# A change to a kernel

A Trainium2 kernel in raw Bass. Each change is traced through the code before it is run; then its result is given, and at the end why.

## The inputs

From the reference program:

~~~python
D_MODEL = 1024
BATCH = 1
SEQ = 512
DEPTH = 1
ATT_PATTERNS = ((128, 1), (512, 4), (2048, 16))
ATT_GROUPS = len(ATT_PATTERNS)
ATT_HEADS = 8
ATT_HEAD_DIM = 64
ATT_WIDTH = ATT_HEADS * ATT_HEAD_DIM
ATT_BLOCK = 128
RWKV_WIDTH = D_MODEL
RWKV_HEAD_DIM = 64
RWKV_HEADS = RWKV_WIDTH // RWKV_HEAD_DIM
DECAY_LORA = 64
AAA_LORA = 64
GATE_LORA = 160
D_FF = 2816
CONV_WIDTH = 3
N_BRANCHES = 2
ATT_IN = ATT_GROUPS * 3 * ATT_WIDTH
RWKV_IN = 3 * RWKV_WIDTH + DECAY_LORA + AAA_LORA + GATE_LORA
GATE_IN = N_BRANCHES * D_MODEL
N_IN = ATT_IN + RWKV_IN + GATE_IN
RMS_EPS = 1e-6
GN_EPS = 64e-5
CHUNK = 64
Q_BLOCK = 128
MLA_HEADS = 8
MLA_NOPE = 64
MLA_ROPE = 32
MLA_QK = MLA_NOPE + MLA_ROPE
MLA_V = 64
Q_LORA = 256
KV_LORA = 128
ROPE_BASE = 10000.0
CA_HEADS = 8
CA_HEAD_DIM = 64
LEFT_CHUNKS = 8
BAND = (LEFT_CHUNKS + 1) * CHUNK
MAX_REL = 256
MLA_WIDTH = MLA_HEADS * MLA_V
CA_WIDTH = CA_HEADS * CA_HEAD_DIM
N_GROUPS = 4
EXPERTS_PER_GROUP = 8
TOP_K = 2
EXPERT_FF = 256
def setup_inputs(seed=0):
    out = dict(first_inputs(seed))
    for name, value in second_inputs(seed + 1).items():
        if name != "x":
            out[name + "_2"] = value
    return out
def setup_inputs(seed=0):
    import zlib
    import numpy as np
    out = dict(_drawn_inputs(seed))
    spreads = {}
    factors = {'norm1_w': 2.967,
     'b_gate': 4.536,
     'w2': 7.34,
     'a0': 4.233,
     'k_k': 4.53,
     'k_a': 3.9,
     'lnx_w': 4.505,
     'lnx_b': 7.19,
     'conv_b': 3.769,
     'g_mix_2': 4.79,
     'g_q_2': 8.0,
     'g_kv_2': 8.0,
     'b_rg_2': 18.691,
     'b_re_2': 17.972,
     'g_final_2': 7.793,
     'g_ffn_2': 5.404}
    for name, (base, spread) in spreads.items():
        noise = np.random.default_rng([zlib.crc32(name.encode()), seed]).standard_normal(out[name].shape)
        drawn = base * np.exp(spread * noise) if base else spread * noise
        out[name] = __import__('jax').numpy.asarray(drawn.astype(out[name].dtype))
    for name, factor in factors.items():
        out[name] = (out[name] * factor).astype(out[name].dtype)
    return out
~~~

## The kernel

This version passes the check below. Parts that the changes do not touch are left out, as marked.

~~~python
from contextlib import ExitStack
import numpy as np
import concourse.bass as bass
from concourse import mybir
F32 = mybir.dt.float32
F32R = mybir.dt.float32r
I32 = mybir.dt.int32
ACT = mybir.ActivationFunctionType
ALU = mybir.AluOpType
AX = mybir.AxisListType
P = 128
T = 512
D = 1024
KT = D // P
R = 4
SLOT = 2048
EPS = 1e-6
GN_EPS = 64e-5
KAPPA = float(np.exp(-0.5))
# ... lines 20 to 23 left out
SLOTS = 64
# ... lines 25 to 34 left out
def shape_constants():
    p = np.arange(P)[:, None]
    parts = []
    at = {}
    def add(name, a):
        at[name] = (sum(x.shape[1] for x in parts), a.shape[1])
        parts.append(np.ascontiguousarray(a, dtype=np.float32))
    add("ident", (p == np.arange(P)[None, :]))
# ... lines 43 to 52 left out
    add("restart", np.broadcast_to((np.arange(T) % C != 0)[None, :], (P, T)))
# ... lines 54 to 56 left out
    add("rank", np.broadcast_to(8.0 - np.arange(8)[None, :], (P, 8)))
# ... lines 58 to 65 left out
    add("slots", np.broadcast_to(np.arange(SLOTS)[None, :], (P, SLOTS)))
    add("rows", np.broadcast_to(SLOTS * np.arange(32)[None, :], (P, 32)))
    return np.concatenate(parts, axis=1), at
# ... lines 69 to 99 left out
    engine = JOBS[i][2]
# ... lines 101 to 103 left out
        self.eng, self.sem, self.n, self.off = eng, sem, 0, 0
# ... lines 105 to 108 left out
    def done(self, ins):
        self.eng.wait_ge(self.sem, self(ins))
def build(nc, a, stop=99):
    with ExitStack() as ctx:
        offset_of = {}
        def sb(name, shape, dt=F32):
            offset_of[name] = -(-nc.sbuf_base // 32) * 32
            return ctx.enter_context(nc.sbuf_tensor(name, shape, dt))
        def sem(name):
            return ctx.enter_context(nc.semaphore(name))
# ... lines 119 to 124 left out
        arena = sb("arena", [P, 37888])
        ps = ctx.enter_context(nc.psum_tensor("ps", [P, 8, 512], F32))
        def area(at, *dims):
            n = int(np.prod(dims))
            v = arena[:, at:at + n]
            if len(dims) == 1:
                return v
            if len(dims) == 2:
                return v.rearrange("p (a b) -> p a b", b=dims[1])
            return v.rearrange("p (a b c) -> p a b c", b=dims[1], c=dims[2])
# ... lines 135 to 139 left out
        ident, ones, headones, eye64 = cst("ident"), cst("ones"), cst("headones"), cst("eye64")
        ACC = area(36608, 5, 256)
        ADA_TILE = [area(at, 4, 256) for at in (32512, 33536)]
        x_in = area(20480, KT, T)
        FIRST_ON_PE = FIRST["lora"]
# ... lines 145 to 168 left out
        def rounded(name, at, *shape):
            return nc.alloc_sbuf_tensor_at(name, [P, *shape], F32R, offset=at)
        H_HIGH = rounded("h_high", offset_of["arena"] + 19456 * 4, KT, T)
        H1_HIGH = rounded("h1_high", offset_of["arena"] + 24320 * 4, KT, T)
        W1_HIGH = rounded("w1_high", offset_of["arena"] + 20224 * 4, 2, SLOT)
        H_LOW = rounded("h_low", offset_of["hT"], KT, T)
        W_HIGH = rounded("w_high", offset_of["arena"] + 23552 * 4, 2, SLOT)
        WO_HIGH = rounded("w_o_high", offset_of["arena"] + 4096 * 4, 2, SLOT)
        MERGED_HIGH = rounded("merged_one_high", offset_of["arena"] + 8192 * 4, KT, T)
        MERGED_LOW = rounded("merged_one_low", offset_of["arena"] + 28416 * 4, KT, T)
        HID_HIGH = rounded("hid_high", offset_of["arena"] + 4096 * 4, FT, T)
        HID_LOW = (rounded("hid_low_first", offset_of["arena"] + 15360 * 4, 2, T),
                   rounded("hid_low_rest", offset_of["arena"] + 27648 * 4, FT - 2, T))
        W_LOW = rounded("w_low", offset_of["ring"], R, SLOT)
# ... lines 183 to 191 left out
        PROBT2 = [[area(at, T) for at in (30720, 35328)], [area(at, T) for at in (35840, 36352)]]
# ... lines 193 to 200 left out
        OUT_W_HIGH = ([rounded(f"w_small_{i}", offset_of["arena"] + (13824 + i * 1024) * 4, SLOT // 2)[:, :] for i in range(2)]
                      + [rounded(f"w_large_{i}", offset_of["arena"] + (16896 + i * SLOT) * 4, SLOT)[:, :] for i in range(2)])
        OA_HIGH = [rounded(f"oa_high_{k}", offset_of["arena"] + at * 4, T)[:, :] for k, at in enumerate((12800, 13312, 15872, 16384))]
        OA_LOW = rounded("oa_low", offset_of["arena"] + 31232 * 4, 4, T)
        OB_HIGH, OB_LOW = [rounded("ob_" + n, offset_of["arena"] + at * 4, 4, T) for n, at in (("high", 25088), ("low", 33280))]
        H3_HIGH = rounded("h3_high", offset_of["arena"] + 20992 * 4, KT, T)
        M2_HIGH, M2_LOW = [rounded("merged2_" + n, offset_of["arena"] + at * 4, KT, T) for n, at in (("high", 27136), ("low", 6656))]
# ... lines 208 to 214 left out
            size = SLOT // 2 if i < 4 or (i < 12 and i % 2 == 1) else SLOT
            high = OUT_W_HIGH[i % 2 + (2 if i >= 4 else 0)]
            return m, high[:, 0:size], ring[:, m % R, 0:size], W_LOW[:, m % R, 0:size]
        H4_HIGH, H4_LOW = [rounded("h4_" + n, offset_of["arena"] + at * 4, KT, T) for n, at in (("high", 6656), ("low", 10752))]
        IN2_W_HIGH = [rounded(f"in2_w_high_{i}", offset_of["arena"] + at * 4, SLOT)[:, :] for i, at in enumerate((18944, 20992, 14848, 28672))]
        def in2_weight(i):
            m = FIRST["in2"] + i
            size = SLOT // 2 if i == 2 else SLOT
            return m, IN2_W_HIGH[i if i < 2 else 2 + i % 2][:, 0:size], ring[:, m % R, 0:size], W_LOW[:, m % R, 0:size]
# ... lines 224 to 233 stand in the diff
        RL, LOGITS = area(12672, 4, 36), area(8192, T)
        rt_ = [area(12832 + 160 * i, 160) for i in range(12)]
        C2S = small[:, 88:96]
        mod2 = small[:, 96:144]
        rt_e = area(14880, 20)
# ... lines 239 to 245 stand in the diff
        GY, GX = area(16384, 8, D), area(24576, 4, D)
        EXPERT_W = [ring[:, (FIRST["moe"] + i) % R, :] for i in range(R)] + [area(28672 + i * SLOT, SLOT) for i in range(2)]
        SECOND_W = [area(at + i * SLOT, SLOT) for at, count in ((16384, 4), (32768, 2)) for i in range(count)]
        EPSC, GNC, ZERO, ONE, ZSINK = [small[:, i:i + 1] for i in range(5)]
        EPS_SQUARED = small[:, 16:17]
        WEIGHED = small[:, 80:88]
        SQUARES = area(16896, 4, T)
        RSTD_F = area(34304, T)
        NM, DEN = [small[:, at:at + 4].rearrange("p (a b) -> p a b", b=2) for at in (6, 10)]
# ... lines 255 to 289 left out
        ADDED_AT = {1: 0, 2: KT - 1, 4: 3 * (KT - 1)}
        SQUARED_AT = {0: 0, 1: KT, 2: 2 * KT, 4: 4 * KT, 5: 5 * KT}
        norm_scaled, norm_applied = sem("norm_scaled"), sem("norm_applied")
        SCALED_AT, APPLIED_AT = {1: 0, 3: 8, 4: 16}, {1: 0, 3: 8, 2: 16, 4: 24}
        h_high, w_high, w_low = [sem(n) for n in ("h_high_made", "weights_high_made", "weights_low_made")]
        h1_high, h1_low, w_split, w1_high = [sem(n) for n in ("h1_high_made", "h1_low_made", "weights_split", "weights_cast")]
        convd, silud, hidd = sem("conv_scaled"), sem("silu_ready"), sem("hidden_ready")
        silu_c, got_bias, got_pos, got_router = sem("silu_c"), sem("got_bias"), sem("got_positions"), sem("got_router")
        bias_row, bias_out = sem("bias_row"), sem("bias_out")
# ... lines 299 to 305 stand in the diff
        gu_done, down_made, placed, gathered, xe_ready, silu_m, mhid = [sem(n) for n in (
            "gate_up_done", "down_made", "placed", "gathered", "tokens_ready", "moe_silu", "moe_hidden")]
        expert_full = [sem("expert_" + n) for n in ("gate_even", "gate_odd", "up_even", "up_odd", "down_even", "down_odd")]
        second_full = [sem("second_" + n) for n in ("gate_even", "gate_odd", "up_even", "up_odd", "down_even", "down_odd")]
        hid_turned, hid_ready = sem("moe_hidden_turned"), sem("moe_hidden_ready")
        copied = {"A": sem("result_by_act"), "D": sem("result_by_dve")}
        y_stored = [sem("results_stored_even"), sem("results_stored_odd")]
        fetched = [sem(f"fetched{i}") for i in range(4)]
        mixed = [sem(f"mixed_{i}") for i in range(4)]
# ... lines 315 to 318 left out
        HALVES = {"lora": (0, 3), "rkv": (0, 24), "rw_out": (8, 8), "qk": (12, 12), "v": (6, 6),
# ... lines 320 to 323 left out
        for ph, _k in PHASES:
            BEFORE[ph] = {"A": na, "D": nd}
            x_, y_ = HALVES.get(ph, (0, 0))
            na, nd = na + x_, nd + y_
# ... lines 328 to 335 left out
        def bc(v, n):
            return v.unsqueeze(2).broadcast_to([v.shape[0], v.shape[1], n])
        def rep(v, n):
            return v.unsqueeze(1).broadcast_to([v.shape[0], n, v.shape[1]])
# ... lines 340 to 343 left out
        def rep2(v):
            return v.unsqueeze(1).unsqueeze(1).broadcast_to([P, 2, 4, C])
# ... lines 346 to 350 left out
        def parts1(pair, i):
            qt, hp = pair
# ... lines 353 to 362 left out
            for g, e, bank, at in ((0, 0, 4, 0), (1, 1, 1, 0), (0, 1, 4, 256), (1, 0, 0, 0), (2, 1, 3, 0), (2, 0, 2, 0)):
# ... lines 364 to 366 left out
                scores.append((e, g, q_, k_, ps[:, bank, at:at + n_[g]], offs[g], maskl[g]))
            return {"scores": scores, "ahead": 1, "bank_read": (3, 2, 3, 4, 5, 6), "tiles": len(vals[0]), "values": vals, "scale": 0.125}
        def parts_mla(pair, i):
            qt, hp = pair
# ... lines 371 to 375 left out
        def parts_band(pair, i):
            qt, hp = pair
# ... lines 378 to 389 left out
        def _(sp):
# ... lines 391 to 414 left out
            def load_ada(step):
                for i in ADA_STEPS[step]:
# ... lines 417 to 419 left out
                    rows = a[name].rearrange("(k p) c -> p k c", p=P)[:, i % 2 * 4:i % 2 * 4 + 4]
                    sp.dma_start(ADA_TILE[i % 2], rows[:, :, j * 256:j * 256 + 256]).then_inc(ada_full[i % 2], 16)
# ... lines 422 to 438 left out
            for step in range(20):
                if step in (0, 6, 12, 16):
                    load(wcols(a["w_rwkv_out"], (0, 6, 12, 16).index(step) * 256))
                load_ada(step)
# ... lines 443 to 467 left out
            with sp.Fori(0, 5) as i:
                for j in range(R):
                    m = first + j
                    sp.wait_ge(half_done, i * (2 * R) + (2 * (m - R) + 2))
                    up_load(m, bass.ds(i * (R * P) + j * P, P))
            for j in range(20, 22):
                m = first + j
                sp.wait_ge(half_done, 2 * (m - R) + 2)
                up_load(m, bass.ds(j * P, P))
# ... lines 477 to 512 left out
            for part, w, c_ in PARTS:
                for e in range(2):
                    sp.wait_ge(half_done, 2 * (n[0] - R) + 2 * min(2 * part + e, R - 1) + 2)
                    expert_load(EXPERT_W[2 * part + e], w, c_, bass.ds(e, 1), expert_full[2 * part + e])
            for part, w, c_ in PARTS:
                for e in range(2):
                    expert_load(SECOND_W[2 * part + e], w, c_, bass.ds(2 + e, 1), second_full[2 * part + e])
            for part, w, c_ in PARTS:
                sp.wait_ge(*((gu_done, 3), (gu_done, 4), (down_made, 2))[part])
                for e in range(2):
                    expert_load(EXPERT_W[2 * part + e], w, c_, bass.ds(4 + e, 1), expert_full[2 * part + e])
            for part, w, c_ in PARTS:
                sp.wait_ge(*((gu_done, 7), (gu_done, 8), (down_made, 4))[part])
                for e in range(2):
                    expert_load(EXPERT_W[2 * part + e], w, c_, bass.ds(6 + e, 1), expert_full[2 * part + e])
            sp.wait_ge(rounds_ready, 1)
            rounds = sp.value_load(NRD[0:1, 0:1].bitcast(I32), min_val=1, max_val=T // SLOTS)
            with sp.Fori(2, rounds * 8) as q:
                quad = sp.snap(q % 8, min_val=0, max_val=7)
                for j in range(2):
                    pair = q * 2 + j
                    for part, w, c_ in PARTS:
                        sp.wait_ge(*((gu_done, pair * 2 + 1), (gu_done, pair * 2 + 2), (down_made, pair + 1))[part])
                        for e in range(2):
                            expert_load(EXPERT_W[2 * part + e], w, c_, bass.ds(quad * 4 + (2 * j + e), 1), expert_full[2 * part + e])
# ... lines 538 to 543 left out
        def _(pe):
# ... lines 545 to 591 left out
            for i in range(len(FIRST_W)):
                pe.wait_ge(first_summed, i + 1)
                for hf in range(2):
                    at = 2 * (FIRST_ON_PE + i) + hf
                    mm = pe.matmul(ps[:, 7, at:at + 1], FIRST_SUM[:, i, hf * P:hf * P + P], ones[:, 0:1], start=True, stop=True)
# ... lines 597 to 756 left out
            def columns_of(step):
                for i in ADA_STEPS[step] if step >= 0 else ():
# ... lines 759 to 779 left out
            def out_half(w, hf, bank, pieces, first_piece):
                wl, wh = w
                n_ = len(pieces)
                for k, (_, high, low) in enumerate(pieces):
                    pe.wait_ge(piece_low, first_piece + k + 1)
                    for i_, (w_, x_) in enumerate(((wl, high), (wh, low), (wh, high))):
                        mm = pe.matmul(ps[:, bank, :], w_[:, k, hf * P:hf * P + P], x_,
# ... lines 787 to 806 left out
            def split_half(wl, wh, hf, bank):
                for k in range(KT):
                    for i_, (w_, x_) in enumerate(((wl, H1_HIGH), (wh, H_LOW), (wh, H1_HIGH))):
                        mm = pe.matmul(ps[:, bank, :], w_[:, k, hf * P:hf * P + P], x_[:, k, :],
# ... lines 811 to 820 left out
            def token_major(phase, count):
                drain_psum(pe, phase)
                for t in range(count):
                    wl, wh = split_slot()
                    for hf in range(2):
                        hh = 2 * t + hf
                        alternate(phase, hh)
                        for tt in range(2):
                            tok = (2 * hf + tt) * P
                            for k in range(KT):
                                for i_, (w_, x_) in enumerate(((wh, H_LOW), (wl, H1_HIGH), (wh, H1_HIGH))):
                                    mm = pe.matmul(ps[:, hh % 4, tt * 256:tt * 256 + 256], x_[:, k, tok:tok + P],
# ... lines 833 to 861 left out
            def attend(u0, parts_of, prob, probT, gates_beside=0):
                def scores(i):
                    pt = parts_of(pairs[i], i)
                    for x, (e, g, q_, k_, out, at, mask) in enumerate(pt["scores"]):
# ... lines 866 to 870 left out
                def turn(i):
                    n_ = parts_of(pairs[i], i)["tiles"]
                    for e in range(2):
                        pe.wait_ge(probbed, 2 * (u0 + i) + e + 1)
                        for t_ in range(n_):
# ... lines 876 to 880 left out
                            mm = pe.transpose(ps[:, 5 + g % 2, t_ % 4 * P:t_ % 4 * P + P],
                                              prob[i % 2][e][:, t_ * P:t_ * P + P], ident)
# ... lines 883 to 921 left out
            for t in range(4):
                m = slot()
                for hf in range(2):
# ... lines 925 to 930 left out
                    for k in range(KT):
                        if hh == 0:
                            pe.wait_ge(merged_low, k + 1)
                        for i_, (w_, x_) in enumerate(((wl, MERGED_HIGH), (wh, MERGED_LOW), (wh, MERGED_HIGH))):
                            mm = pe.matmul(ps[:, hh % 4, :], w_[:, k, hf * P:hf * P + P], x_[:, k, :],
# ... lines 936 to 940 left out
            def up_slot(m, fv, hbase):
                pe.wait_ge(w_low, fv)
                for g in range(2):
# ... lines 944 to 947 left out
                    for k in range(KT):
                        if m == first and g == 0:
                            applied(1, k)
                        for i_, (w_, x_) in enumerate(((wl, H_HIGH), (wh, H_LOW), (wh, H_HIGH))):
                            mm = pe.matmul(ps[:, (2 * (m - first) + g) % 4, :], w_[:, k, :], x_[:, k, :],
# ... lines 953 to 957 left out
            with pe.Fori(0, 5) as i:
# ... lines 959 to 962 left out
            for mm_ in range(4):
                for part, kts in enumerate((8, 8, 6)):
# ... lines 965 to 969 left out
                    for hf in range(2):
# ... lines 971 to 975 left out
                        for k in range(kts):
# ... lines 977 to 980 left out
                            for i_, (w_, x_) in enumerate(((wl, HID_HIGH[:, kt, :]), (wh, x_low), (wh, HID_HIGH[:, kt, :]))):
                                mm = pe.matmul(ps[:, hh % 4, :], w_[:, k, hf * P:hf * P + P], x_,
# ... lines 983 to 996 left out
            for t in range(7):
                wl, wh = in2_slot(t)
                for hf in range(1 if t == 2 else 2):
                    alternate("in2", o)
                    for k in range(KT):
                        if o == 0:
                            applied(3, k)
                        for i_, (w_, x_) in enumerate(((wl, H4_HIGH), (wh, H4_LOW), (wh, H4_HIGH))):
                            mm = pe.matmul(ps[:, o % 4, :], w_[:, k, hf * P:hf * P + P], x_[:, k, :],
# ... lines 1006 to 1008 left out
            for t in range(7, 9):
                wl, wh = in2_slot(t)
                for hf in range(2):
                    alternate("in2", o)
                    for tt in range(2):
                        tok = (2 * hf + tt) * P
                        for k in range(KT):
                            for i_, (w_, x_) in enumerate(((wh, H4_LOW), (wl, H4_HIGH), (wh, H4_HIGH))):
                                mm = pe.matmul(ps[:, o % 4, tt * 256:tt * 256 + 256], x_[:, k, tok:tok + P], w_[:, k, :],
# ... lines 1018 to 1095 left out
            for g in range(8):
# ... lines 1097 to 1099 left out
                for k in range(4):
                    mm = pe.transpose(ps[:, 4 + g % 2, k * P:k * P + P], hT[:, g % 2 * 4 + k, tt * P:tt * P + P], ident)
                mm.then_inc(h2_made, 1)
                if g == 1:
                    pe.wait_ge(logits_copied, 1)
                    for t_ in range(4):
                        mm = pe.transpose(ps[:, 7, t_ * 36:t_ * 36 + 36], LOGITS[0:36, t_ * P:t_ * P + P], ident[0:36, 0:36])
                    mm.then_inc(logits_turned, 1)
            pe.wait_ge(selected, 1)
            for tt in range(4):
                for t_ in range(tt + 1):
                    mm = pe.matmul(ps[:, 6, tt * 32:tt * 32 + 32], BEF if t_ == tt else ones, SEL[:, t_, :],
                                   start=(t_ == 0), stop=(t_ == tt))
            mm.then_inc(ranked, 1)
            for t_ in range(4):
                mm = pe.matmul(ps[:, 3, 0:32], ones, SEL[:, t_, :], start=(t_ == 0), stop=(t_ == 3))
            mm.then_inc(counted, 1)
# ... lines 1117 to 1160 stand in the diff
                for e in range(2):
                    pe.wait_ge(full_[4 + e], loaded)
                for c in range(2):
                    for f in range(2):
                        for e in range(2):
                            w = weights[4 + e].rearrange("p (k c) -> p k c", c=D)
# ... lines 1167 to 1177 stand in the diff
                    mm = pe.transpose(ps[:, MIX_BANK[k], tt * P:tt * P + P], GX[:, tt, k * P:k * P + P], ident)
                    if tt == 3:
                        mm.then_inc(mix_turned, 1)
            pe.wait_ge(freed["D"], BEFORE["moe"]["D"] + 1)
            norm_sum(5)
        @block.scalar
        def _(act):
            lg = Link(act, logged)
            act.wait_ge(got_const, 32)
            def norm_square(k, ready, value):
                act.wait_ge(ready, value)
# ... lines 1189 to 1211 left out
            for i, (dst, rows) in enumerate(((LOW, P), (GLO, P), (GLO2, 32))):
                act.wait_ge(half_done, 2 * FIRST["lora"] + (1, 2, 4)[i])
                act.activation(dst[0:rows], ps[0:rows, i, :], ACT.Identity,
                               scale=OMU[0:rows, 24 + i:25 + i], bias=ZERO[0:rows]).then_inc(scaled, 1)
# ... lines 1216 to 1221 left out
            act.activation(ZSINK, ZERO, ACT.Copy).then_inc(lora_ready, 1)
# ... lines 1223 to 1227 left out
            def empty_copied(q, name, dst):
                for g in range(2):
                    made_wait(q, name, g)
                    act.activation(dst(g), pair_bank(name, g), ACT.Copy).then_inc(emptA, 1)
            for q in range(4):
# ... lines 1233 to 1272 left out
                for g in range(2):
                    made_wait(q, "h", g)
                    act.activation(ST[:, 4 * g:4 * g + 4, 2 * q:2 * q + 2, :].rearrange("p c s k -> p s c k"),
                                   chunks2(pair_bank("h", g)), ACT.Copy).then_inc(emptA, 1)
# ... lines 1277 to 1310 left out
            for k in range(KT):
                act.activation(H1_HIGH[:, k, :], hT[:, k, :], ACT.Copy).then_inc(h1_high, 1)
            def cast_weights(i):
# ... lines 1314 to 1319 left out
                act.activation(W1_HIGH[:, m % 2, :], ring[:, m % R, :], ACT.Copy).then_inc(w1_high, 1)
# ... lines 1321 to 1325 left out
            for i in range(12):
                act.wait_ge(half_done, 2 * FIRST["qk"] + 2 * i + 1)
                act.activation(QK[:, 2 * i, :], ps[:, 2 * i % 4, :], ACT.Copy).then_inc(freed["A"], 1)
                cast_weights(i + 2)
            for i in range(6):
                act.wait_ge(half_done, 2 * FIRST["v"] + 2 * i + 1)
                act.activation(VT[:, 0:2, i * 256:i * 256 + 256], ps[:, 2 * i % 4, :].rearrange("p (a b) -> p a b", b=256),
                               ACT.Copy).then_inc(freed["A"], 1)
# ... lines 1334 to 1343 left out
            def lat_gate_copy():
# ... lines 1345 to 1347 left out
                act.activation(LAT_GATE[i], ps[:, 4, :], ACT.Copy).then_inc(freed["A"], 1)
            def out_weight_high(i):
                if i >= 16:
                    return
                m, high, full_, _ = out_weight(i)
# ... lines 1353 to 1355 left out
                act.activation(high, full_, ACT.Copy).then_inc(out_w_high, 1)
            def high_piece(piece):
                act.activation(piece[1], piece[0], ACT.Copy).then_inc(piece_high, 1)
            def attend(u0, parts_of, prob, probT, gates_beside=False, split_beside=False):
# ... lines 1360 to 1366 left out
                def copies(i, e):
# ... lines 1368 to 1371 left out
                    for t_ in range(0, n_, 4):
# ... lines 1373 to 1376 left out
                        act.activation(probT[i % 2][e][:, t_ * P:(t_ + k) * P], ps[:, 5 + g % 2, 0:k * P],
                                       ACT.Copy).then_inc(turnedS, 1)
# ... lines 1379 to 1395 left out
            def wo_cast(t):
# ... lines 1397 to 1402 left out
                act.activation(WO_HIGH[:, t % 2, :], ring[:, m % R, :], ACT.Copy).then_inc(wo_high, 1)
            act.wait_ge(outed, 16)
            for i in range(8):
                act.wait_ge(freed["D"], BEFORE["at_out"]["D"] + i + 1)
                act.activation(MERGED_HIGH[:, i, :], merged[:, i, :], ACT.Copy).then_inc(merged_high, 1)
# ... lines 1408 to 1410 left out
            def weights_high(j, i=0):
                m = up_first + j
                act.wait_ge(full[m % R], full_value(m) + 32 * i)
                act.activation(W_HIGH[:, j % 2, :], ring[:, m % R, :], ACT.Copy).then_inc(w_high, 1)
            def down_weights_high(d):
# ... lines 1416 to 1419 left out
                act.activation(W_HIGH[:, d % 2, 0:size], ring[:, m % R, 0:size], ACT.Copy).then_inc(w_high, 1)
# ... lines 1421 to 1428 left out
            for k in range(KT + 1):
# ... lines 1430 to 1433 left out
                if k >= 1:
                    act.wait_ge(logged, h_value[k - 1])
                    act.activation(H_HIGH[:, k - 1, :], hT[:, k - 1, :], ACT.Copy).then_inc(h_high, 1)
# ... lines 1437 to 1449 left out
            def up_col(tap, g, jj, cb):
                base = (COL_AT["conv_w"] + tap * 44 if tap < 3 else COL_AT["conv_b"]) + g * FT
                i = cb(jj)
                return cols[:, base + i:base + i + 1] if isinstance(i, int) else cols[:, bass.ds(i + base, 1)]
# ... lines 1454 to 1458 left out
            with act.Fori(0, 4) as i:
# ... lines 1460 to 1475 left out
            def in2_weight_high(i):
                if i >= 9:
                    return
                m, high, full_, _ = in2_weight(i)
# ... lines 1480 to 1482 left out
                act.activation(high, full_, ACT.Copy).then_inc(in2_w_high, 1)
# ... lines 1484 to 1497 left out
            for k in range(KT + 1):
# ... lines 1499 to 1502 left out
                if k >= 1:
                    act.wait_ge(logged, h_value[k - 1])
                    act.activation(H4_HIGH[:, k - 1, :], hT[:, k - 1, :], ACT.Copy).then_inc(h4_high, 1)
# ... lines 1506 to 1510 left out
            def psum_out(phase, o, dst, src, v):
                act.wait_ge(half_done, 2 * FIRST[phase] + v)
                act.activation(dst, src, ACT.Copy).then_inc(freed["A"], 1)
# ... lines 1514 to 1578 left out
            for g in range(8):
                act.wait_ge(h2_made, g + 1)
                act.activation(H2T[:, g // 2, g % 2 * 512:g % 2 * 512 + 512], ps[:, 4 + g % 2, :], ACT.Copy).then_inc(h2_ready, 1)
            act.wait_ge(h2_ready, 8)
            for hf in range(2):
                for tt in range(4):
                    act.activation(H2_HIGH[:, tt, hf * 512:hf * 512 + 512], H2T[:, tt, hf * 512:hf * 512 + 512],
                                   ACT.Copy).then_inc(h2_high, 1)
            act.activation(SINK[:, 0:1], ZERO, ACT.Copy).then_inc(copied["A"], 1)
            for b in range(2):
                act.activation(SINK[:, 2 + b:3 + b], ZERO, ACT.Copy).then_inc(y_stored[b], 16)
# ... lines 1590 to 1623 stand in the diff
                norm_square(k, freed["D"], BEFORE["moe"]["D"] + k + 1)
            norm_root(5)
        @block.gpsimd
        def _(pool):
            if stop < 1:
                return
            for q in range(4):
                for li, b in enumerate(LEVELS):
                    for g in range(2):
                        if li == 0:
# ... lines 1634 to 1641 left out
            def weights_low(j, value):
                pool.wait_ge(w_high, value)
# ... lines 1644 to 1647 left out
            with pool.Fori(0, 5) as i:
# ... lines 1649 to 1663 left out
            pool.tensor_copy(BROW[0:8, 0:255], BROW[0:8, 255:256].broadcast_to([8, 255])).then_inc(pool_link, 1)
            pool.wait_ge(pool_link, 1)
            pool.dma_start(a["bias_scratch"][:, 0:16, :], BROW[0:8, :].unsqueeze(1).broadcast_to([8, 16, 640])).then_inc(bias_out, 16)
            pool.wait_ge(bias_out, 16)
            for i in range(8):
                pool.dma_start(BT[16 * i:16 * i + 16], bass.AP(a["bias_scratch"].tensor, 127 - 16 * i, [[639, 16], [P * 640, 8], [1, T]])).then_inc(got_bias, 16)
# ... lines 1670 to 1678 left out
            rounds = pool.value_load(NRD[0:1, 0:1].bitcast(I32), min_val=1, max_val=T // SLOTS)
            with pool.Fori(0, rounds) as r:
                pool.wait_ge(indexed, r + 1)
                for b in range(2):
                    pool.wait_ge(y_stored[b], r * 128 + 144)
                pool.tensor_tensor(SINK[:, 10:11], ZERO, ZERO, ALU.add).then_inc(round_held, 1)
                for tt in range(4):
                    for w in range(2):
                        pool.indirect_dma_start(GY[:, 2 * tt + w, :], None, a["y_scratch"],
                                                bass.IndirectOffsetOnAxis(ap=IDX[:, 2 * tt + w:2 * tt + w + 1], axis=0)).then_inc(fetched[tt], 16)
                pool.wait_ge(round_held, r + 1)
        @block.vector
        def _(dve):
            lk = Link(dve, dve_link)
            tt, ts, stt = dve.tensor_tensor, dve.tensor_scalar, dve.scalar_tensor_tensor
# ... lines 1694 to 1701 left out
            lk.done(ts(OMU, col("mu", 0, 27), -1.0, 1.0, ALU.mult, ALU.add))
            ts(OKA, col("k_a", 0, 8), -1.0, 1.0, ALU.mult, ALU.add).then_inc(consts_made, 1)
            def add_rows(j, w, c, first):
                if first and j >= 5:
                    dve.wait_ge(columned, j - 4)
                for k in range(len(c)):
                    if first and k == 0:
                        ins = ts(ACC[:, j % 5, :], w[:, 0, :], c[0], None, ALU.mult)
# ... lines 1710 to 1713 left out
            def ada_rest(step):
                for i in ADA_STEPS[step]:
# ... lines 1716 to 1722 left out
            def gain(m, which, w):
                lk.done(ts(GAIN, m[:, which * 24 + 8:which * 24 + 16], 1.0, None, ALU.add))
# ... lines 1725 to 1729 left out
            for i, w in enumerate(FIRST_W):
                dve.wait_ge(first_full[i], 16)
                lk.done(ts(FIRST_SUM[:, i, :], w[:, 0, :], col("c", 0), None, ALU.mult))
# ... lines 1733 to 1745 left out
            def shift(dst, bank, mu, rows=P):
# ... lines 1747 to 1749 left out
                stt(dst[0:rows, 1:T], ps[0:rows, bank, 0:T - 1], mu[0:rows], dst[0:rows, 1:T],
                    ALU.mult, ALU.add).then_inc(freed["D"], 1)
            for i, (dst, rows) in enumerate(((LOW, P), (GLO, P), (GLO2, 32))):
                shift(dst, i, col("mu", 24 + i), rows)
# ... lines 1754 to 1770 left out
            for q in range(4):
# ... lines 1772 to 1781 left out
                for s in range(2):
# ... lines 1783 to 1785 left out
                    lk.done(ts(t_[9], t_[1], col("k_k", 2 * q + s), None, ALU.mult))
                    tt(t_[10], t_[9], t_[9], ALU.mult).then_inc(chan, 1)
                for s in range(2):
                    made_wait(q, "ssq", s)
                    ts(tmp[s][10], ps[:, job_bank("ssq", s), :], 1e-24, None, ALU.max).then_inc(emptD, 1)
                    add_previous(2 + s)
                for s in range(2):
# ... lines 1793 to 1796 left out
                    lk.done(ts(t_[10], t_[4], col("k_a", j), OKA[:, j:j + 1], ALU.mult, ALU.add))
# ... lines 1798 to 1905 left out
            def out_weight_low(i):
                if i >= 16:
                    return
                _, high, full_, low = out_weight(i)
                dve.wait_ge(out_w_high, i + 1)
                tt(low, full_, high.bitcast(F32), ALU.subtract).then_inc(out_w_low, 1)
# ... lines 1912 to 1916 left out
            def attend(u0, parts_of, prob, OT, split_beside=False):
                def peaks(i):
# ... lines 1919 to 1922 left out
                    for x, (e, g, _, _, out, at, mask) in enumerate(pt["scores"]):
                        dve.wait_ge(scored, SCORED[u] + pt["bank_read"][x])
                        dve.tensor_tensor_reduce(out=prob[i % 2][e][:, at:at + mask.shape[1]], in0=out, in1=mask,
# ... lines 1926 to 1932 left out
                    ts(NM[:, i % 2, :], peak, -pt["scale"], None, ALU.mult).then_inc(peaked, 1)
                def denominators(i):
                    dve.wait_ge(probbed, 2 * (u0 + i) + 2)
                    lk.done(dve.reciprocal(RD, DEN[:, i % 2, :]))
                    tt(DIAG, rep(ident, 2), bc(RD, P), ALU.mult).then_inc(diag_made, 1)
# ... lines 1938 to 1988 left out
            def in2_weight_low(i):
                if i >= 9:
                    return
                _, high, full_, low = in2_weight(i)
                dve.wait_ge(in2_w_high, i + 1)
                tt(low, full_, high.bitcast(F32), ALU.subtract).then_inc(in2_w_low, 1)
# ... lines 1995 to 2023 left out
            def up_slot(jj, cb, lbase):
# ... lines 2025 to 2036 left out
                high, low = ((HID_HIGH[:, i, :], HID_LOW[0][:, i, :]) if isinstance(i, int) else
                             [v.rearrange("p a t -> p (a t)") for v in (HID_HIGH[:, bass.ds(i, 1), :], HID_LOW[1][:, bass.ds(i - 2, 1), :])])
# ... lines 2039 to 2043 left out
            def up_col(tap, g, jj, cb):
                base = COL_AT["conv_w"] + tap * 44 + g * FT
                i = cb(jj)
                return cols[:, base + i:base + i + 1] if isinstance(i, int) else cols[:, bass.ds(i + base, 1)]
# ... lines 2048 to 2050 left out
            with dve.Fori(0, 5) as i:
# ... lines 2052 to 2073 left out
            C2 = float(np.float32(int((2 * np.pi - C1) * 2 ** 22) / 2 ** 22))
            C3 = float(2 * np.pi - C1 - C2)
            PI_ = float(np.nextafter(np.float32(np.pi), np.float32(0)))
            lk.done(dve.tensor_copy(ANG[:, 2, :], ANG[:, 3, :].bitcast(I32)))
            lk.done(ts(ANG[:, 2, :], ANG[:, 2, :], cst("freq"), None, ALU.mult))
            for i_, quarter in enumerate((0.0, 0.25)):
                o_, tr = ANG[:, i_, :], ANG[:, 3, :]
                lk.done(ts(tr, ANG[:, 2, :], 1.0 / (2 * np.pi), quarter, ALU.mult, ALU.add))
                lk.done(ts(tr, tr, ROUND, -ROUND, ALU.add, ALU.add))
# ... lines 2083 to 2085 left out
                lk.done(ts(o_, o_, quarter * 2 * np.pi, PI_, ALU.add, ALU.min))
                ins = ts(o_, o_, -PI_, None, ALU.max)
# ... lines 2088 to 2092 left out
            lk.done(ts(SIN, ANG[:, 0, :], cst("rotsign"), None, ALU.mult))
# ... lines 2094 to 2136 left out
            ts(ONE, ZERO, 1.0, None, ALU.add).then_inc(band_ready, 1)
# ... lines 2138 to 2176 left out
            rank = lambda k: cst("rank")[:, 0:k].unsqueeze(1).broadcast_to([P, 4, k])
# ... lines 2178 to 2203 left out
            lk.done(ts(W1, ex[:, :, 4], 1.0, None, ALU.add))
# ... lines 2205 to 2214 left out
            def low_tokens(hf):
                for tt_ in range(4):
                    dve.wait_ge(h2_high, 4 * hf + tt_ + 1)
                    tt(H2_LOW[:, tt_, hf * 512:hf * 512 + 512], H2T[:, tt_, hf * 512:hf * 512 + 512],
                       H2_HIGH[:, tt_, hf * 512:hf * 512 + 512].bitcast(F32), ALU.subtract).then_inc(h2_low, 1)
            low_tokens(0)
            dve.wait_ge(ranked, 1)
            dve.wait_ge(counted, 1)
            lk.done(dve.tensor_copy(RK, ps[:, 6, 0:128].rearrange("p (t e) -> p t e", e=32)))
            lk.done(dve.tensor_reduce(NRD[:, 1:2], ps[:, 3, 0:32], AX.X, ALU.max))
            lk.done(ts(NRD[:, 1:2], NRD[:, 1:2], 1.0 / SLOTS, (SLOTS - 1.0) / SLOTS - 0.5 + 0.5 / SLOTS, ALU.mult, ALU.add))
            lk.done(ts(NRD[:, 1:2], NRD[:, 1:2], ROUND, -ROUND, ALU.add, ALU.add))
            dve.tensor_copy(NRD[:, 0:1].bitcast(I32), NRD[:, 1:2]).then_inc(rounds_ready, 1)
# ... lines 2228 to 2243 stand in the diff
                lk.done(tt(SEL, F_, RK, ALU.mult))
                red(two(RANK2)[:, :, w], SEL, ALU.add)
                lk.done(tt(F_, F_, rep(ROWS, 4), ALU.mult))
                red(two(ROW0)[:, :, w], F_, ALU.add)
            lk.done(dve.memset(GX, 0.0))
            dve.wait_ge(rounds_ready, 1)
            rounds = dve.value_load(NRD[0:1, 0:1].bitcast(I32), min_val=1, max_val=T // SLOTS)
            def mix_second(r, tt_):
                dve.wait_ge(half_mixed, r * 4 + (tt_ + 1))
                stt(GX[:, tt_, :], GY[:, 2 * tt_ + 1, :], WGT_IN[:, 2 * tt_ + 1:2 * tt_ + 2], GX[:, tt_, :],
                    ALU.mult, ALU.add).then_inc(mixed[tt_], 1)
            with dve.Fori(0, rounds) as r:
                ts(RANK_IN, RANK2, 0.0, SLOTS - 1.0, ALU.max, ALU.min).then_inc(round_link, 1)
                dve.wait_ge(round_link, r * 5 + 1)
                tt(IDX, RANK_IN, ROW0, ALU.add).then_inc(indexed, 1)
                tt(WGT_IN, RANK_IN, RANK2, ALU.is_equal).then_inc(round_link, 1)
                dve.wait_ge(round_link, r * 5 + 2)
                tt(WGT_IN, WGT_IN, WGT, ALU.mult).then_inc(round_link, 1)
                ts(RANK2, RANK2, -float(SLOTS), None, ALU.add).then_inc(round_link, 1)
# ... lines 2263 to 2271 stand in the diff
                        dve.wait_ge(hid_turned, pair + 1)
                        dve.tensor_copy(MHT.rearrange("p f s -> p (f s)"), ps[:, 6, 0:256]).then_inc(hid_ready, 1)
# ... lines 2274 to 2280 stand in the diff
                    dve.wait_ge(fetched[tt_], r * 32 + 32)
                    stt(GX[:, tt_, :], GY[:, 2 * tt_, :], WGT_IN[:, 2 * tt_:2 * tt_ + 1], GX[:, tt_, :],
                        ALU.mult, ALU.add).then_inc(half_mixed, 1)
                    if tt_ >= 1:
                        mix_second(r, tt_ - 1)
                mix_second(r, 3)
            for k in range(KT):
                dve.wait_ge(mix_turned, k + 1)
                stt(xT[:, k, :], ps[:, MIX_BANK[k], :], mod2[:, 40 + k:41 + k], xT[:, k, :], ALU.mult, ALU.add).then_inc(freed["D"], 1)
# ... lines 2290 to 2292 left out
def kernel(**inputs):
# ... lines 2294 to 2303 left out
    aps["y_scratch"] = nc.dram_tensor("y_scratch", (32 * SLOTS, D), F32, kind="Internal").ap()
# ... lines 2305 to 2339 left out
~~~

## The check

Each version is built for the chip and then run in the instruction-level simulator with its race detector on. The run must end, and the outputs must be finite and agree with the reference within bounds. A version can fail by a data race, a semaphore race, a deadlock, NaN or inf, wrong values, a read of memory that it has not written, or a refusal by the build. The simulator fills memory that was never written with NaN and refuses most reads of bytes that still belong to an earlier tile.

## Change 1, to the kernel above

~~~diff
--- before.py
+++ after.py
@@ -224,10 +224,8 @@
         H2T = area(4096, 4, D)
         H2_HIGH = rounded("h2_high", offset_of["hT"], 4, D)
         H2_LOW = rounded("h2_low", offset_of["arena"] + 4096 * 4, 4, D)
-        PICKS = rounded("picks", offset_of["arena"] + 10240 * 4, 2, 4, 2 * SLOTS)
-        TOK = area(36864, 2, 512)
-        TOK_BANK = (7, 0)
-        XE = area(8192, 2, 8, 2 * SLOTS)
+        PICKS = rounded("picks", offset_of["arena"] + 10240 * 4, 4, 4 * SLOTS)
+        XE = [[area(at, 2, 4 * SLOTS) for at in (8192, 8704, 9216, 9728)], [area(at, 2, 4 * SLOTS) for at in (36864, 37376, 15872, 32768)]]
         SG, MH, MHT = area(11264, 256), area(11520, 256), area(11776, 2, 2 * SLOTS)
         YO = area(12288, 2, D)
         WR, BRT = area(12288, KT, 36), area(12576, 36)
@@ -239,7 +237,7 @@
         MCON = area(14912, 224)
         BEF, SLOT_NO, ROWS = MCON[:, 0:128], MCON[:, 128:192], MCON[:, 192:224]
         SEL, F1, F2 = [area(15136 + 128 * i_, 4, 32) for i_ in range(3)]
-        RK, RM = area(15520, 4, 32), area(15648, 4, 34)
+        RK, RM = area(15520, 4, 32), area(15648, 4, 36)
         NRD, SINK = area(15844, 4), area(15848, 12)
         IDX = area(15796, 8).bitcast(mybir.dt.uint32)
         WGT, ROW0, RANK2, RANK_IN, WGT_IN = [area(15804 + 8 * i_, 8) for i_ in range(5)]
@@ -299,7 +297,6 @@
         lat_sq, lat_sum, lat_root, lat_ready = [sem("latent_" + n) for n in ("squared", "summed", "rooted", "ready")]
         angled, rotated, band_ready = sem("angled"), sem("sines"), sem("band_ready")
         h2_high, h2_low = sem("h2_high_made"), sem("h2_low_made")
-        tok_copied, tok_turned = sem("tokens_copied"), sem("tokens_turned")
         logits_copied, logits_turned = sem("logits_copied"), sem("logits_turned")
         routed, route_exp, h2_made, h2_ready, selected, ranked, counted, rounds_ready, indexed = [sem(n) for n in (
             "logits_made", "route_exp", "h2_made", "h2_ready", "selected", "ranked", "counted", "rounds_ready", "indexed")]
@@ -1117,44 +1114,52 @@
             pe.wait_ge(h2_ready, 8)
             pe.wait_ge(rounds_ready, 1)
             rounds = pe.value_load(NRD[0:1, 0:1].bitcast(I32), min_val=1, max_val=T // SLOTS)
-            def gather(value, par, hf):
-                pe.wait_ge(placed, value)
+            def gather(k):
                 for tt in range(4):
                     for i_, x_ in enumerate((H2_LOW, H2_HIGH)):
-                        mm = pe.matmul(ps[:, hf, :], PICKS[:, par, tt, :], x_[:, tt, hf * 512:hf * 512 + 512],
+                        rows = x_[:, tt, :].rearrange("s (p k) -> s k p", k=KT)
+                        mm = pe.matmul(ps[:, k // 2 % 2, k % 2 * 256:k % 2 * 256 + 256], rows[:, k, :], PICKS[:, tt, :],
                                        start=(tt == 0 and i_ == 0), stop=(tt == 3 and i_ == 1))
-                mm.then_inc(gathered, 1)
-            tok_rows = TOK.rearrange("s h c -> s (h c)").rearrange("s (p k) -> s k p", k=KT)
-            def turn_tokens(value, hf):
-                pe.wait_ge(tok_copied, value)
-                for k in range(4):
-                    mm = pe.transpose(ps[:, TOK_BANK[hf], k * P:k * P + P], tok_rows[:, hf * 4 + k, :], ident)
-                mm.then_inc(tok_turned, 1)
-            for hf in range(2):
-                pe.wait_ge(h2_low, 4 * hf + 4)
-                gather(2, 0, hf)
-            for hf in range(2):
-                turn_tokens(2, hf)
-            def expert_pair(pair, j, weights, full_, loaded):
-                pe.wait_ge(xe_ready, pair * 2 + 2)
+                if k % 2:
+                    mm.then_inc(gathered, 1)
+            pe.wait_ge(h2_low, 8)
+            pe.wait_ge(placed, 4)
+            for k in range(KT):
+                if k in (4, 6):
+                    pe.wait_ge(xe_ready, k // 2 - 1)
+                gather(k)
+            def expert_pair(step, j, par, pair, weights, full_, loaded):
+                if j == 0:
+                    pe.wait_ge(xe_ready, step * 4 + 3)
                 for part in range(2):
                     for k in range(KT):
+                        if j == 0 and part == 0 and k == 6:
+                            pe.wait_ge(xe_ready, step * 4 + 4)
                         for e in range(2):
                             if k == 0:
                                 pe.wait_ge(full_[2 * part + e], loaded)
                             w = weights[2 * part + e].rearrange("p (k c) -> p k c", c=256)
                             mm = pe.matmul(ps[e * SLOTS:(e + 1) * SLOTS, 2 + part, 0:256],
-                                           XE[:, j, k, e * SLOTS:(e + 1) * SLOTS], w[:, k, :],
+                                           XE[par][k // 2][:, k % 2, (2 * j + e) * SLOTS:(2 * j + e + 1) * SLOTS], w[:, k, :],
                                            start=(k == 0), stop=(k == KT - 1))
                     mm.then_inc(gu_done, 1)
-                gather(pair * 2 + 4, 1 - j, 0)
-                gather(pair * 2 + 4, 1 - j, 1)
+                if j == 0:
+                    pe.wait_ge(placed, step * 4 + 8)
+                    gather(0)
+                    gather(1)
+                else:
+                    pe.wait_ge(xe_ready, step * 4 + 5)
+                    gather(4)
                 pe.wait_ge(mhid, pair + 1)
                 for f in range(2):
                     mm = pe.transpose(ps[:, 6, f * P:f * P + P], MH[:, f * P:f * P + P], ident)
                 mm.then_inc(hid_turned, 1)
-                turn_tokens(pair * 2 + 4, 0)
-                turn_tokens(pair * 2 + 4, 1)
+                if j == 0:
+                    pe.wait_ge(xe_ready, step * 4 + 4)
+                    gather(2)
+                    gather(3)
+                else:
+                    gather(5)
                 pe.wait_ge(hid_ready, pair + 1)
                 pe.wait_ge(copied["A"], pair + 1)
                 pe.wait_ge(copied["D"], pair + 1)
@@ -1167,11 +1172,18 @@
                             mm = pe.matmul(ps[e * SLOTS:(e + 1) * SLOTS, 4 + c, :], MHT[:, f, e * SLOTS:(e + 1) * SLOTS],
                                            w[:, f, c * 512:c * 512 + 512], start=(f == 0), stop=(f == 1))
                 mm.then_inc(down_made, 1)
-            expert_pair(0, 0, EXPERT_W, expert_full, 16)
-            expert_pair(1, 1, SECOND_W, second_full, 16)
-            with pe.Fori(1, rounds * 8) as q:
-                for j in range(2):
-                    expert_pair(q * 2 + j, j, EXPERT_W, expert_full, q * 32 + j * 16)
+                if j:
+                    pe.wait_ge(xe_ready, step * 4 + 6)
+                    gather(6)
+                    gather(7)
+            expert_pair(0, 0, 0, 0, EXPERT_W, expert_full, 16)
+            expert_pair(0, 1, 0, 1, SECOND_W, second_full, 16)
+            for j in range(2):
+                expert_pair(1, j, 1, 2 + j, EXPERT_W, expert_full, 32 + 16 * j)
+            with pe.Fori(1, rounds * 4) as q:
+                for par in range(2):
+                    for j in range(2):
+                        expert_pair(q * 2 + par, j, par, q * 4 + (2 * par + j), EXPERT_W, expert_full, q * 64 + (32 * par + 16 * j))
             for tt in range(4):
                 pe.wait_ge(mixed[tt], rounds)
                 for k in range(KT):
@@ -1590,34 +1602,30 @@
             act.wait_ge(rounds_ready, 1)
             rounds = act.value_load(NRD[0:1, 0:1].bitcast(I32), min_val=1, max_val=T // SLOTS)
             ybuf = a["y_scratch"].rearrange("(e t) d -> t e d", t=2 * SLOTS)
-            def copy_tokens(value, hf):
+            def tokens(value, par, quarter):
                 act.wait_ge(gathered, value)
-                act.activation(TOK[:, hf, :], ps[:, hf, :], ACT.Copy).then_inc(tok_copied, 1)
-            def tokens(value, par, hf):
-                act.wait_ge(tok_turned, value)
-                act.activation(XE[:, par, 4 * hf:4 * hf + 4].rearrange("p k s -> p (k s)"), ps[:, TOK_BANK[hf], :],
-                               ACT.Copy).then_inc(xe_ready, 1)
-            copy_tokens(1, 0)
-            copy_tokens(2, 1)
-            tokens(1, 0, 0)
-            tokens(2, 0, 1)
+                act.activation(XE[par][quarter].rearrange("p k s -> p (k s)"), ps[:, quarter % 2, :], ACT.Copy).then_inc(xe_ready, 1)
+            for quarter in range(4):
+                tokens(quarter + 1, 0, quarter)
             with act.Fori(0, rounds) as r:
-                with act.Fori(0, 8) as i:
-                    for j in range(2):
-                        pair = r * 16 + i * 2 + j
+                with act.Fori(0, 4) as i:
+                    for par, j in ((0, 0), (0, 1), (1, 0), (1, 1)):
+                        pair = r * 16 + i * 4 + (2 * par + j)
+                        quarters = r * 32 + i * 8 + (4 * par + 5)
                         act.wait_ge(gu_done, pair * 2 + 3)
                         act.activation(SG, ps[:, 2, 0:256], ACT.Silu).then_inc(silu_m, 1)
-                        copy_tokens(pair * 2 + 3, 0)
-                        copy_tokens(pair * 2 + 4, 1)
-                        tokens(pair * 2 + 3, 1 - j, 0)
-                        tokens(pair * 2 + 4, 1 - j, 1)
+                        tokens(quarters + 2 * j, 1 - par, 2 * j)
+                        if j == 0:
+                            tokens(quarters + 1, 1 - par, 1)
                         act.wait_ge(down_made, pair + 2)
-                        act.wait_ge(y_stored[j], r * 128 + i * 16 + 16)
+                        act.wait_ge(y_stored[j], r * 128 + i * 32 + (16 * par + 16))
                         act.activation(YO[:, j, 0:512], ps[:, 4, :], ACT.Copy).then_inc(copied["A"], 1)
                         act.wait_ge(copied["A"], pair + 2)
                         act.wait_ge(copied["D"], pair + 2)
-                        act.dma_start(ybuf[:, bass.ds(i * 2 + j, 1), :].rearrange("t e d -> t (e d)"),
+                        act.dma_start(ybuf[:, bass.ds(i * 4 + (2 * par + j), 1), :].rearrange("t e d -> t (e d)"),
                                       YO[:, j, :]).then_inc(y_stored[j], 16)
+                        if j:
+                            tokens(quarters + 3, 1 - par, 3)
                 for tt in range(4):
                     act.wait_ge(mixed[tt], r + 1)
             for k in range(KT):
@@ -2228,16 +2236,16 @@
             far = 4096.0
             lk.done(stt(RM[:, :, 0:32], SEL, -far, RK, ALU.mult, ALU.add))
             lk.done(ts(RM[:, :, 0:32], RM[:, :, 0:32], far, None, ALU.add))
-            lk.done(ts(RM[:, :, 32:34], RM[:, :, 0:2], -float(SLOTS), None, ALU.add))
+            lk.done(ts(RM[:, :, 32:36], RM[:, :, 0:4], -float(SLOTS), None, ALU.add))
             ts(SINK[:, 4:5], ZERO, 1.0, None, ALU.add).then_inc(copied["D"], 1)
             ts(SINK[:, 6:7], ZERO, 1.0, None, ALU.add).then_inc(down_made, 1)
             ts(SINK[:, 8:9], ZERO, 1.0, None, ALU.add).then_inc(gu_done, 2)
-            def place(col_, par, second):
+            def place(col_, which):
                 rank_ = RM[:, :, col_:col_ + 1] if isinstance(col_, int) else RM[:, :, bass.ds(col_, 1)]
-                tt(PICKS[:, par, :, second * SLOTS:(second + 1) * SLOTS], SLOT_NO.unsqueeze(1).broadcast_to([P, 4, SLOTS]),
+                tt(PICKS[:, :, which * SLOTS:(which + 1) * SLOTS], SLOT_NO.unsqueeze(1).broadcast_to([P, 4, SLOTS]),
                    rank_.broadcast_to([P, 4, SLOTS]), ALU.is_equal).then_inc(placed, 1)
-            place(0, 0, 0)
-            place(1, 0, 1)
+            for which in range(4):
+                place(which, which)
             low_tokens(1)
             two = lambda ap: ap.rearrange("p (t w) -> p t w", w=2)
             for w, F_ in enumerate((F1, F2)):
@@ -2263,9 +2271,10 @@
                 with dve.Fori(0, 8) as i:
                     for j in range(2):
                         pair = r * 16 + i * 2 + j
-                        dve.wait_ge(down_made, pair + 1)
-                        for second in range(2):
-                            place(i * 4 + (2 * j + 2 + second), 1 - j, second)
+                        if j == 0:
+                            dve.wait_ge(gathered, r * 32 + i * 4 + 4)
+                            for which in range(4):
+                                place(i * 4 + (4 + which), which)
                         dve.wait_ge(gu_done, pair * 2 + 4)
                         dve.wait_ge(silu_m, pair + 1)
                         tt(MH, ps[:, 3, 0:256], SG, ALU.mult).then_inc(mhid, 1)
@@ -2274,7 +2283,7 @@
                         dve.wait_ge(down_made, pair + 2)
                         dve.wait_ge(y_stored[j], r * 128 + i * 16 + 16)
                         dve.tensor_copy(YO[:, j, 512:D], ps[:, 5, :]).then_inc(copied["D"], 1)
-                dve.wait_ge(placed, r * 32 + 34)
+                dve.wait_ge(placed, r * 32 + 36)
                 ts(RM, RM, -float(SLOTS), None, ALU.add).then_inc(round_link, 1)
                 dve.wait_ge(round_link, r * 5 + 5)
                 for tt_ in range(4):
~~~

### Trace

1. Hunks in order.
- Layout: `PICKS` becomes [P,4,256] at arena word 10240. `XE` becomes eight [2,256] areas at 8192, 8704, 9216, 9728 and 36864, 37376, 15872, 32768. `TOK` and `TOK_BANK` go.
- `RM` grows from (4,34) to (4,36) at 15648.
- Semaphores `tok_copied`, `tok_turned` go.
- PE: `gather(k)` multiplies straight into banks 0/1; `expert_pair` is rescheduled with `xe_ready`, `placed`, `gathered`.
- PE loops: three peeled calls, then `Fori(1, rounds*4)`.
- ACT: `tokens` copies bank 0/1 to `XE`; loop of 4 trips with four pairs.
- DVE: four `place` calls per step; `RM[:, :, 32:36]`; wait on `gathered`; `placed` constant 36.

2. Sizes. `PICKS`: 4*256 = 1024 words, 10240..11264; before 2*4*128 = 1024. `SG` starts at 11264, so it fits. `RM`: 4*36 = 144, 15648..15792; `IDX` is at 15796. It fits. The first four `XE` areas take 8192..10240, where the old `XE` had 2*8*128 = 2048 words.

3. Do the other `XE` areas hit live data? 36864..37376 was `TOK` (1024 words to 37888), so 36864 and 37376 are the old `TOK`; 37376+512 = 37888, the arena's end. 15872: `SINK` is 15848..15860, and `GY` starts at 16384; 15872..16384 is free. 32768..33280 is the last question.

4. `SECOND_W = [area(at + i * SLOT, SLOT) for at, count in ((16384, 4), (32768, 2)) ...]`: entries 4 and 5 are 32768..34816 and 34816..36864, the down weights of experts 2 and 3. `XE[1][3]` at 32768 lies inside `SECOND_W[4]`. Who writes it first? ACT `tokens(quarters + 3, 1 - par, 3)` with par=0, j=1, after the wait `down_made >= pair + 2` with pair=1, i.e. 3. `down_made` starts at 1 from DVE's bump, so 3 means pairs 0 and 1 have finished their down matmuls. Pair 1 is the only reader of `SECOND_W`, so the write follows the last read. Its load was awaited by PE through `full_[4 + e]` with `second_full`, before those matmuls. Closed by `act.wait_ge(down_made, pair + 2)` before the copy. `SECOND_W[0..3]` covers 16384..24576, which `GY` covers too, unchanged in this diff.

5. Is 15872 quarter (`XE[1][2]`) or 36864 used by something earlier? `OA_HIGH` uses 15872 long before; its users are ordered by later phases. `ACC` at 36608 is from ada, also earlier. `GX` ends at 28672 and `EXPERT_W[4]`, `[5]` are 28672..32768, ending exactly at 32768. No overlap.

6. `gather(k)` shapes. Out [128 partitions, 256 columns]; lhsT is `rows[:, k, :]`, [s=128 tokens, p=128] with step 8, F32R; rhs `PICKS[:, tt, :]` is [128,256] F32R. Output = H2^T times picks, giving d = p*8+k by slot. Weights had used `tok_rows` with the same "(p k)" split, so channel order agrees. Columns `k % 2 * 256` in bank `k // 2 % 2`. Two groups sit in one bank: gather(0) ends with stop before gather(1) starts; the second start clears bits only, and the Trainium skill's PSUM page says data stays. Fine. A strided stationary operand of step 8 is an ordinary access pattern; the step is within bounds for the encoding. The F32R operand is written by ACT/DVE into F32R tensors, so rounding is produced by a writer.

7. PE initial. `h2_low >= 8`: DVE does low_tokens(0), then four `place`, then low_tokens(1): total 8. `placed >= 4`. gather 0,1 → `gathered` 1 bank 0; 2,3 → 2 bank 1; for 4 waits `xe_ready >= 1`, for 6 `>= 2`. ACT `tokens(1..4, 0, quarter)`: quarter 0 reads bank 0, so bank 0 is free at `xe_ready` 1. Good. ACT and `h2_high` data: H2_LOW depends on it, so it is ordered. H2_LOW shares bytes with `H2T` and each low block is made in place; `h2_ready` and `h2_high` are unaffected.

8. Step 0, j=0 (pair 0): waits `xe_ready >= 3`, at k=6 `>= 4`. k//2 = 0,1,2 need quarters 0..2, k=6 quarter 3. Right. Then `placed >= 8`. DVE loop pair 0, j=0: `gathered >= r*32+i*4+4` = 4, then `place(4..7)`. `gathered` 4 means all reads of `PICKS` are done, and the increment sits on gather(7)'s last matmul. PE then gather(0), gather(1) into bank 0: its old content was copied by quarter 2, `xe_ready >= 3`; waited. `gathered` 5. Then `mhid >= 1`, transposes, then `xe_ready >= 4`, gather(2,3) bank 1: `gathered` 6. ACT pair 0: quarters = 5; tokens(5, par 1, quarter 0), tokens(6, par 1, quarter 1): `xe_ready` 5, 6. Pair 0's other order: ACT waits `gu_done >= 3`; with a seed of 2 this is the first part, good.

9. j=1 (pair 1): `xe_ready >= 5` then gather(4) bank 0, after quarter 0 copy. gather(5): `gathered` 7. ACT tokens(7, 1, 2) → 7. After down: `xe_ready >= 6`, gather(6), gather(7) bank 1 → `gathered` 8. ACT tokens(8, 1, 3) → 8. Does ACT block PE in pair 1? ACT in pair 1 needs `gathered` 7, given before `mhid` wait; `mhid` comes from DVE. PE's `copied["A"] >= 2` is satisfied by pair 0's copy plus seed. No cycle. Step 1 then waits `xe_ready` 1*4+3 = 7 and 8 at k=6. Matches.

10. Could ACT overwrite `XE` under read? tokens into `XE[1 - par]` during step s; step s-1 read that parity. ACT writes quarter 0 after `gathered` = 4s+5, whose matmuls follow PE's gate/up of step s, j=0. TensorE completes matmuls in order, so reads of step s-1 are finished. Quarter 3 at 32768 for later `par=1` steps reaches only `XE[0]`.

11. Middle and last trips. Step s waits `placed >= 4s+8`: DVE trip at i gives 4(i+1)+4. DVE loop `Fori(0, 8) as i` with j in 2 covers pairs i*2+j, 16 per round, step = r*8+i; `gathered >= r*32+i*4+4` matches. Places columns i*4+4..i*4+7; at i=7 columns 32..35, the next round's first four less 64. End `placed` = r*32+36: matches 4 + 32(r+1). RM is then lowered.

12. ACT's `i` runs 0..3 with pairs i*4+..; quarters at i=3, par=1, r=0: 24+9 = 33, and step 7 makes gathered 33..36. Matches. `y_stored[j]` wait: old i_old = 2i+par, 16*i_old+16 = i*32+16*par+16. Correct. PE `Fori(1, rounds*4)`: q=1, par 0 gives step 2, pair 4; `loaded` = 64. Expert loads on `expert_full`: pair 0 → 16, pair 2 → 32, pair 3 → 48, pair 4 → 64. Agrees with peeled `32 + 16*j`, and pair 4 = SP's q=2, j=0.

13. Bank conflicts: banks 0/1 have PE writes and ACT reads only, ordered by `gathered`/`xe_ready`. Bank 7, formerly token transposes, is now idle after `logits_turned`. Banks 0 and 1 beforehand: the earlier reader is in left-out lines, but the old gathers also wrote 0 and 1. `counted` uses bank 3, read by DVE before `rounds_ready`. End: `MIX_BANK[k]` banks are hidden; they may include 0 or 1. The final step's ACT tokens(…,3) precedes ACT's `mixed` waits, but PE's `mixed` wait comes through DVE: `fetched` after pool's `y_stored` wait. The final copy of bank 1 (quarter 3) on ACT follows its last store issue, so nothing in `mixed[tt]` orders PE's mix transpose after it.

14. Is that copy's bank reused? If bank 1 is in `MIX_BANK`, PE would write after `mixed[0] >= rounds`. That chain crosses an HBM store and gathers, but semaphore-wise ACT's quarter 3 read is unordered. The old order had tokens before the store. The value of `MIX_BANK` is left out. The eight entries `MIX_BANK[k]` for KT=8 each hold a full [128,512] output across tt, and `GX` transposes for every k accumulate in one bank until tt=3, so eight live banks are required: the loop is tt outer, k inner, and all eight k stay open. PSUM has exactly eight banks, hence banks 0 and 1 are both used.

15. Does another line order it? PE's last own wait is `xe_ready >= step*4+6` before gather(6), meaning quarter 1 was copied. After gather(7), PE goes to `mixed[tt]`. ACT's quarter 3 increments `xe_ready` to 4s+8, and no PE wait reads it after the last step. DVE's `mixed` depends on pool `fetched`, pool on `indexed` and `y_stored` = all stores done, both issued before the copy in ACT's order. Quarter 2's copy precedes that store in ACT order, and `copied["A"]` completion waits cover it. Quarter 3 remains unordered against PE's write to bank 1; likewise for gather(7) itself, but that is the same engine.

16. Forecast: counts, space, shapes and `XE`/`SECOND_W` reuse all hold. The remaining fault is ACT's final read of bank 1 against PE's mix transposes, which no semaphore chain orders on any schedule; a race detector working from semaphores would flag it, even though timing normally separates the two.

Verdict before the run: it fails with a data race (chance of passing: 36 in 100).

### Result

The version failed with a data race.

~~~text
PsumBankConflict: PSUM bank conflict (core 0): PE WRITE(ps) and the earlier Activation READ(ps) both use PSUM bank 1, partitions 0-31, and nothing orders them: the earlier instruction is Activation instruction #937 and engine PE is only synchronized with Activation instructions through #935.
Prior Instruction I-15135 : ACT Activation wait:S[gathered]>=R[Activation_tmp_15132] out=[dt.float32@arena_set+9728:[[37888, 128], [1, 512]]] in=[dt.float32@ps_set+512:[[4096, 128], [1, 512]], 0, 1, 0] func=ActivationFunctionType.Copy  update:S[tokens_ready]++1
Current Instruction I-13036 :  PE Matmult out=[dt.float32@ps_set+512:[[4096, 128], [1, 128]]] in=[dt.float32@const_set:[[1546, 128], [1, 128]], dt.float32@arena_set+24832:[[37888, 128], [1, 128]]] start_tensor_calc=True stop_tensor_calc=True is_transpose=True tile_size=(128, 128) tile_position=(0, 0) 
~~~

## Trying a fix

Step 15 found this fault. PE's transpose I-13036 writes bank 1 while ACT's copy I-15135, `tokens(quarters + 3, 1 - par, 3)`, instruction #937 reading bank 1 into arena word 9728, is past #935, the last one PE is ordered after.

~~~diff
--- before.py
+++ after.py
@@ -1185,4 +1185,5 @@
                     for j in range(2):
                         expert_pair(q * 2 + par, j, par, q * 4 + (2 * par + j), EXPERT_W, expert_full, q * 64 + (32 * par + 16 * j))
+            pe.wait_ge(xe_ready, rounds * 32 + 4)
             for tt in range(4):
                 pe.wait_ge(mixed[tt], rounds)
~~~

`xe_ready` rises 4 times before the loop and 4 times in each of 8 steps per round, so `rounds * 32 + 4` counts every token copy, the last one included. ACT needs only the final `gathered`, which PE has issued before this wait, so no cycle arises. The risk is a second fault in the mix or final norm, or in the values, which the stopped run never reached. Chance of passing: 88 in 100.

The patched version passed the check.

The run confirms that one added wait ends the reported conflict and that no second fault stood behind it in the check; it was not run on a chip. It cures the fault, but also holds back the transposes that PE issues ahead of the first one into bank 1. The message's operand at arena word 24832 is `GX` at tt 0, k 2, so these are the two for k 0 and 1; a wait just before the k 2 transpose would be narrower. "ACT needs only the final `gathered`" is false: its queue also passes `copied["D"]` and `y_stored` waits first, which close no cycle.

## Why change 1 failed

The deciding rule, no unordered access by two engines to one bank and quadrant, is in the Trainium skill's PSUM page, which reports harm when accesses coincide. Before the change the token copies stood ahead of the `YO` copy and the store, so the chain through `mixed[tt]` covered them. The transposes wait for that store and the fetches, and the copied tokens go unused, so harm to a chip is unclear.

The trace in hindsight. The forecast before the first run was right, by the right cause: steps 13 to 15 decided it. `MIX_BANK` is left out; step 14 inferred bank 1 from eight full banks, and the result confirms bank 1.

Step 1 miscounts: "three peeled calls" are three call sites that make four calls, for pairs 0 to 3, as step 12 uses them.

Step 6 is false: "Weights had used `tok_rows`". `tok_rows` was the view of the gathered tokens that `turn_tokens` transposed.

Step 9 is false: "`gathered` 7, given before `mhid` wait". `gather(5)`, which raises it, follows the `mhid` wait; no cycle arises, because `mhid` needs `silu_m`, which ACT raises before that copy.

Step 10 misplaces an area: par=1 steps copy quarter 3 to `XE[0][3]` at 9728, while 32768 is `XE[1][3]`, which par=0 steps write.

Step 13 is false: bank 7 "is now idle after `logits_turned`"; step 14's eight banks include it. Its "PE writes and ACT reads only, ordered by `gathered`/`xe_ready`" is false too: DVE reads banks 0 and 1 as mix banks, and the last copy was unordered until the patched version.

Step 14 is false: transposes "accumulate in one bank"; the message shows start and stop both True, and each tt has its own 128 columns. Its count of eight banks stands.

To carry over. When a software-pipelined prefetch moves behind a loop's last store, check that the engine which next reuses its PSUM bank after the loop is still ordered after the last trip's unused copy, by a wait of its own or through another chain, since a chain through that store no longer covers it.
